# A change to a kernel

A Trainium2 kernel in Tile for eight cores. Each change is traced through the code before it is run; then its result is given, and at the end why.

## The inputs

From the reference program:

~~~python
D_MODEL = 1024
BATCH = 1
SEQ = 1024
DEPTH = 2
CTX_LEN = 256
GRID_W = 64
Q_BLOCK = 128
ROPE_BASE = 10000.0
EPS = 1e-6
GQA_HEADS = 8
GQA_KV_HEADS = 2
GQA_HEAD_DIM = 64
MLA_HEADS = 8
MLA_Q_RANK = 256
MLA_KV_RANK = 128
MLA_NOPE_DIM = 64
MLA_ROPE_DIM = 32
MLA_V_DIM = 64
ATTN_WIDTH = GQA_HEADS * GQA_HEAD_DIM + MLA_HEADS * MLA_V_DIM
ATTN_SPLITS = (GQA_HEADS * GQA_HEAD_DIM, GQA_KV_HEADS * GQA_HEAD_DIM, GQA_KV_HEADS * GQA_HEAD_DIM,
               MLA_Q_RANK, MLA_KV_RANK, MLA_ROPE_DIM, ATTN_WIDTH)
ATTN_IN = (GQA_HEADS + 2 * GQA_KV_HEADS) * GQA_HEAD_DIM + MLA_Q_RANK + MLA_KV_RANK + MLA_ROPE_DIM + ATTN_WIDTH
HY_WIDTH = D_MODEL
HY_ORDER = 2
HY_SHORT = 3
HY_BANDS = 16
HY_EMB = 1 + 2 * HY_BANDS
HY_FFN = 64
HY_FAST_DECAY = 0.3
HY_SLOW_DECAY = 1.5
HY_DECAY_TARGET = 1e-2
kernel_name = "hybrid_gqa_mla_hyena_prefix_dit"
~~~

The reference program's inputs, by name, type and shape, before any split over the cores:

~~~text
x: bfloat16 [1, 1024, 1024]
c: bfloat16 [1, 1024]
ctx: bfloat16 [1, 256, 1024]
c_ctx: bfloat16 [1024]
ada_w: bfloat16 [2, 1024, 3072]
ada_b: bfloat16 [2, 3072]
norm_w: bfloat16 [2, 1024]
attn_w_in: bfloat16 [1, 1024, 2208]
attn_q_norm: bfloat16 [1, 64]
attn_k_norm: bfloat16 [1, 64]
mla_q_norm: bfloat16 [1, 256]
mla_kv_norm: bfloat16 [1, 128]
mla_w_uq: bfloat16 [1, 256, 768]
mla_w_ukv: bfloat16 [1, 128, 1024]
attn_w_out: bfloat16 [1, 1024, 1024]
hy_w_in: bfloat16 [1, 1024, 4096]
hy_conv_w: bfloat16 [1, 3, 3072]
hy_conv_b: bfloat16 [1, 3072]
hy_ffn_w1: bfloat16 [1, 33, 64]
hy_ffn_b1: bfloat16 [1, 64]
hy_ffn_w2: bfloat16 [1, 64, 64]
hy_ffn_b2: bfloat16 [1, 64]
hy_ffn_w3: bfloat16 [1, 64, 4096]
hy_ffn_b3: bfloat16 [1, 4096]
hy_freq: bfloat16 [1, 64]
hy_skip: bfloat16 [1, 2, 1024]
hy_w_out: bfloat16 [1, 1024, 1024]
final_norm_w: bfloat16 [1024]
~~~

## The kernel

This version passes the check below. Parts that the changes do not touch are left out, as marked.

~~~python
import contextlib
import math
import ml_dtypes
import numpy as np
import concourse.bass as bass
import concourse.tile as tile
from concourse import mybir
dt = mybir.dt
AF = mybir.ActivationFunctionType
ALU = mybir.AluOpType
AX = mybir.AxisListType
F32, F16, BF16 = dt.float32, dt.float16, dt.bfloat16
GROUP = [list(range(8))]
EPS = 1e-6
DBG = None
def input_shard_spec():
    r = ("core_a", "core_b", "hbm")
    return {
        "x": (None, r, None),
        "ada_w": (None, None, r),
        "ada_b": (None, r),
        "mla_w_ukv": (None, None, r),
    }
def _tables():
    n = 1024
    f = np.concatenate([np.arange(0, 512, 2), np.arange(1, 512, 2)])
    w = 2.0 * np.pi * (f + 0.5) / n
    t = np.arange(512)
    ang = t[:, None] * w[None, :]
    tabs = np.stack([np.cos(ang), -np.sin(ang), np.cos(ang).T / 512.0, -np.sin(ang).T / 512.0])
    tabs = tabs.reshape(4, 4, 128, 512).transpose(0, 2, 1, 3)
    pos = np.arange(n)
    tt = np.linspace(0.0, 1.0, n, dtype=np.float32)
    wp = ((2.0 * math.pi / n) * pos.astype(np.float32))[:, None]
    bands = np.linspace(1e-4, 15, 16, dtype=np.float32)
    emb = np.concatenate([tt[:, None], np.cos(wp * bands), -np.sin(wp * bands)], axis=-1).T
    hi = emb.astype(np.float16)
    emb2 = np.concatenate([hi, (emb - hi.astype(np.float32)).astype(np.float16)], axis=0)
    deltas = np.linspace(math.log(1e-2) / 1.5, math.log(1e-2) / 0.3, 1024, dtype=np.float32)
    dec = np.exp(-tt[:, None].astype(np.float64) * np.abs(deltas)[None, :])
    dec = dec.reshape(8, 128, 8, 128).transpose(2, 1, 0, 3)
    rows = (pos // 64).astype(np.float32)
    cols = (pos % 64).astype(np.float32)
    def rope(rot):
        q = rot // 4
        inv = 10000.0 ** (-np.arange(q, dtype=np.float32) / q)
        ar, ac = rows[:, None] * inv, cols[:, None] * inv
        c = np.concatenate([np.cos(ar), np.cos(ar), np.cos(ac), np.cos(ac)], 1)
        s = np.concatenate([-np.sin(ar), np.sin(ar), -np.sin(ac), np.sin(ac)], 1)
        return c, s
    c64, s64 = rope(64)
    c32, s32 = rope(32)
    rp = np.concatenate([c64, s64, c32, s32], 1).reshape(8, 128, 192)
    h = lambda a: np.ascontiguousarray(a, dtype=np.float16)
    return h(tabs), h(emb2), h(dec), h(rp)
def kernel(tc: tile.TileContext, ins: dict, outs: list) -> None:
    with contextlib.ExitStack() as es:
        _body(tc, ins, outs, es)
def _body(tc, ins, outs, es):
    nc = tc.nc
    class InOrder:
        def __init__(self, eng):
            self._eng = eng
        def __getattr__(self, name):
            fn = getattr(self._eng, name)
            def call(*a, **k):
                r = fn(*a, **k)
                return tc.keep_in_program_order(r) if hasattr(r, "ins") else r
            return call
    V, S, G, PE, SP = (InOrder(e) for e in (nc.vector, nc.scalar, nc.gpsimd, nc.tensor, nc.sync))
    tabs, emb_np, dec_np, rope_np = _tables()
# ... lines 72 to 76 left out
    d_idb = nc.inline_tensor(np.eye(128, dtype=ml_dtypes.bfloat16), name="idb_tab")
    mem = es.enter_context(tc.sbuf_pool(name="mem", bufs=1))
    pB = es.enter_context(tc.psum_pool(name="pB", bufs=2))
    pS = es.enter_context(tc.psum_pool(name="pS", bufs=2))
    pA = es.enter_context(tc.psum_pool(name="pA", bufs=1))
    pF = es.enter_context(tc.psum_pool(name="pF", bufs=1))
    SIZE = {"P": 68 * 1024, "Y": 58 * 1024, "X": 62 * 1024}
    BASE = {"P": 0, "Y": SIZE["P"], "X": SIZE["P"] + SIZE["Y"]}
    top = {"P": 0, "Y": 0, "X": 0}
    peak = {"P": 0, "Y": 0, "X": 0}
    slots = {}
    def place(reg, shape, d):
        nb = mybir.dt.size(d)
        for n in shape[1:]:
            nb *= n
        o = top[reg]
        top[reg] += -(-nb // 32) * 32
        peak[reg] = max(peak[reg], top[reg])
        return BASE[reg] + o
    def TR_(reg):
        return lambda shape, d, name: mem.tile(shape, d, name=name, offset=place(reg, shape, d))
    T, TP, TY = TR_("X"), TR_("P"), TR_("Y")
    def W(shape, d, name, tag, bufs=2, reg="X"):
        if tag not in slots:
            slots[tag] = [0] + [place(reg, shape, d) for _ in range(bufs)]
        q = slots[tag]
        q[0] += 1
        return mem.tile(shape, d, name=name, offset=q[1 + (q[0] - 1) % bufs])
    def dbg(name, ap):
        if DBG is not None:
            DBG(nc, name, ap)
    cnt = [0]
    def ps(pool, tag, shape, d=F32):
        cnt[0] += 1
        return pool.tile(shape, d, name=f"ps{tag}{cnt[0]}", tag=tag)
    def bc(ap, dim, n):
        shp = list(ap.shape)
        shp.insert(dim, n)
        return ap.unsqueeze(dim).broadcast_to(shp)
    def opened(ap):
        n = ap.shape[1]
        return PE.matmul(ap, zrow[:, 0:128], zrow[:, 0:n], start=True, stop=False)
    triggers = []
    def gather(dst, src, pat="R p f -> S p R f", **kw):
        with tc.collective(replica_groups=GROUP, shared_outs=[dst], sems=1) as cc:
            (recv,) = cc.sems
            cc.remote_dma_broadcast_einops(dst, src, remote_sem=recv, **(kw or {"repeat": pat}))
            triggers.append(cc.last_trigger.ins.name)
            cc.wait_inc(recv, 16, acquire=[dst])
    def after_send(inst):
        tc.add_manual_dep(inst.ins, triggers[-1],
                          mybir.DependencyInfo(mybir.DependencyClass.Sync, mybir.DependencyReason.DATA))
        return inst
    def table(fn):
        if fn is not None:
            S.preload_act_table(fn)
        else:
            S.preload_act_table_set("natural_log_exp_and_others")
    pid = SP.partition_id()
    ada0 = T([128, 8, 384], BF16, "ada0")
    emb2 = T([66, 1024], F16, "emb2")
# ... lines 138 to 152 left out
    S.dma_start(out=idb[:], in_=d_idb[:, :])
    SP.dma_start(out=stc[0:8, :], in_=ins["c"][0].rearrange("(k p) -> k p", p=128))
    S.dma_start(out=stc[8:16, :], in_=ins["c_ctx"].rearrange("(k p) -> k p", p=128))
    SP.dma_start(out=ada0[:], in_=ins["ada_w"][0].rearrange("(k p) c -> p k c", p=128))
    S.dma_start(out=xr[:], in_=ins["x"][0])
    SP.dma_start(out=stg[16:22, :], in_=ins["ada_b"].rearrange("l (k p) -> (l k) p", p=128))
    S.dma_start(out=emb2[:], in_=d_emb[:, :])
    S.dma_start(out=id16[:], in_=d_id16[:, :])
    SP.dma_start(out=stg[0:16, :], in_=ins["norm_w"].rearrange("l (k p) -> (l k) p", p=128))
    SP.dma_start(out=W1a[:, 0:4, :], in_=w_in[:, 0:4, 512:1184])
# ... lines 163 to 169 left out
        SP.dma_start(out=w2s[64 * h:64 * h + 64, :], in_=ins["hy_ffn_w2"][0])
    S.dma_start(out=wqk[:, 0, :], in_=ins["attn_q_norm"][0:1, :].broadcast_to([128, 64]))
    S.dma_start(out=wqk[:, 1, :], in_=ins["attn_k_norm"][0:1, :].broadcast_to([128, 64]))
# ... lines 173 to 193 left out
    VM = TP([128, 10, 66], F16, "VM")
# ... lines 195 to 200 left out
    table(AF.Silu)
    p = ps(pS, "S", [128, 16], BF16)
    PE.transpose(p[:], stc[:], idb[0:16, 0:16])
    cols = TP([128, 38], F32, "cols")
    sT = TP([128, 2, 8], F16, "sT")
    S.activation(sT[:], p[:].rearrange("p (a k) -> p a k", a=2), AF.Silu)
    table(None)
    p = ps(pS, "S", [128, 22], BF16)
    PE.transpose(p[:], stg[:], idb[0:22, 0:22])
    V.tensor_copy(cols[:, 16:38], p[:])
    p = ps(pS, "S", [128, 3, 2])
    for j in range(3):
        for k in range(8):
# ... lines 214 to 216 left out
    MA0 = TP([128, 8, 3, 2], F32, "MA0")
    gather(MA0[:].rearrange("p r j a -> p r (j a)"), mod0[:].rearrange("p j a -> p (j a)"))
    m0 = MA0[:].rearrange("p r j a -> p (r j) a")
    a0 = TY([128, 8, 2], F32, "a0")
    after_send(SP.dma_start(out=W1a[:, 4:8, :], in_=w_in[:, 4:8, 512:1184]))
    rope = TY([128, 192], F16, "rope")
    SP.dma_start(out=rope[:], in_=d_rope[bass.ds(pid, 1), :, :].rearrange("a p c -> (a p) c"))
    for h in range(2):
        SP.dma_start(out=W1b[:, 4 * h:4 * h + 4, :], in_=w_in[:, 4 * h:4 * h + 4, 0:512])
    w3v = lambda ap: ap.rearrange("k (s c) -> k s c", s=4)[:, :, bass.ds(pid * 128, 128)]
    SP.dma_start(out=b3p[0:1, :].rearrange("k (s c) -> k s c", s=4), in_=w3v(ins["hy_ffn_b3"][0:1, :]))
    for h in range(2):
        SP.dma_start(out=w3s[64 * h:64 * h + 64, h, :].rearrange("k (s c) -> k s c", s=4), in_=w3v(ins["hy_ffn_w3"][0]))
    dec = TY([128, 8, 128], F16, "dec")
    SP.dma_start(out=dec[:], in_=d_dec[bass.ds(pid, 1)].rearrange("a p t c -> (a p) t c"))
    cw = ins["hy_conv_w"][0].rearrange("j (s c) -> j s c", s=3)
    for j in range(3):
        SP.dma_start(out=stv[3 * j:3 + 3 * j, :], in_=cw[j, :, bass.ds(pid * 128, 128)])
    cb = ins["hy_conv_b"][0].rearrange("(s c) -> s c", s=3)
    SP.dma_start(out=stv[9:12, :], in_=cb[:, bass.ds(pid * 128, 128)])
    SP.dma_start(out=cx[:], in_=ins["ctx"][0].rearrange("(a p) c -> p a c", p=128))
    wuq = T([128, 2, 768], BF16, "wuq")
    SP.dma_start(out=wuq[:], in_=ins["mla_w_uq"][0].rearrange("(k p) c -> p k c", p=128))
    kvo = (pid // 4) * 64
    WKV = TY([128, 8, 128], BF16, "WKV")
    SP.dma_start(out=WKV[:, :, 0:64], in_=w_in[:, :, bass.ds(512 + kvo, 64)])
    SP.dma_start(out=WKV[:, :, 64:128], in_=w_in[:, :, bass.ds(640 + kvo, 64)])
    wukv = TY([128, 128], BF16, "wukv")
    SP.dma_start(out=wukv[:], in_=ins["mla_w_ukv"][0])
    skr = TP([1, 2, 128], BF16, "skr")
    SP.dma_start(out=skr[:], in_=ins["hy_skip"][0:1, :, bass.ds(pid * 128, 128)])
    tab = TP([128, 4, 4, 512], F16, "tab")
    ms = T([128, 3], F32, "ms")
# ... lines 250 to 254 left out
    def stats(xs_, i0):
        n = len(xs_)
        for i, x_ in enumerate(xs_):
            jk = W([128, 1024], BF16, f"jk{i0 + i}", "jk")
            S.activation(jk[:], x_, AF.Square, scale=1.0 / 32, accum_out=ms[:, i0 + i:i0 + i + 1])
        S.activation(rs[:, i0:i0 + n], ms[:, i0:i0 + n], AF.Ln, bias=eps[:])
        S.activation(rs[:, i0:i0 + n], rs[:, i0:i0 + n], AF.Exp, scale=-0.5)
    def rows_T(x_, i, pool, tag, copy):
        V.tensor_scalar(xh[:, i, :], x_, rs[:, i:i + 1], None, ALU.mult)
        p = ps(pool, tag, [128, 8, 128], F16)
        for k in range(8):
            PE.transpose(p[:, k, :], xh[:, i, k * 128:(k + 1) * 128], id16[:])
        if copy is not None:
            copy(xhT[:, :, i * 128:(i + 1) * 128], p[:])
        return p
    MAGIC = 1.5 * 2.0 ** 23
    I2P = 1.0 / (2.0 * math.pi)
    p = ps(pF, "F", [128, 3], BF16)
    PE.transpose(p[:], st3[:].rearrange("p a b -> p (a b)"), idb[0:3, 0:3])
    fc = T([128, 3], F32, "fc")
# ... lines 275 to 279 left out
    def sine(dst, p, c, between=None):
        xs = W([128, 512], F32, f"xs{c}", "xs")
        kk = W([128, 512], F32, f"kk{c}", "kk")
        V.tensor_scalar(xs[:], p[:], fq[:, 0:1], fq[:, c:c + 1], ALU.mult, ALU.add)
        if between is not None:
            between()
        V.tensor_scalar(kk[:], xs[:], MAGIC, MAGIC, ALU.add, ALU.subtract)
        V.tensor_tensor(xs[:], xs[:], kk[:], ALU.subtract)
        S.activation(dst, xs[:], AF.Sin, scale=2.0 * math.pi)
    p = ps(pF, "F", [128, 512])
    for h in range(2):
        PE.matmul(p[64 * h:64 * h + 64, :], w1s[:], emb2[:, 512 * h:512 * h + 512], start=True, stop=True)
    stats([xr[:]], 0)
    table(AF.Silu)
    px = []
    sine(hid[0][:], p, 1, lambda: px.append(rows_T(xr[:], 0, pS, "S", None)))
    V.tensor_copy(xhT[:, :, 0:128], px[0][:])
    p2_ = ps(pF, "F", [128, 512])
    for h in range(2):
        q = slice(64 * h, 64 * h + 64)
        PE.matmul(p2_[q, :], w2s[q, :], hid[0][q, :], start=True, stop=True)
    V.scalar_tensor_tensor(a0[:], m0[:, 8:16, :], 1.0, bc(cols[:, 16:24], 2, 2), ALU.add, ALU.mult)
    for k in range(8):
        V.tensor_scalar(hTl[:, k, :], xhT[:, k, 0:128], a0[:, k, 0:1], m0[:, k, 0:1], ALU.mult, ALU.add)
    pk = ps(pS, "S", [128, 512])
    pc = ps(pS, "S", [128, 160])
    for k in range(8):
        PE.matmul(pk[:], hTl[:, k, :], W1a[:, k, 0:512], start=(k == 0), stop=(k == 7))
# ... lines 308 to 310 left out
    CT = T([128, 10, 64], F16, "CT")
    ST = T([128, 10, 64], F16, "ST")
# ... lines 313 to 329 left out
    def tap_raw(i, a=0):
        p = ps((pF, pA, pS)[a], "FAS"[a], [128, 4, 128])
        PE.matmul(p[:], hid[1][:, (i % 4) * 128:(i % 4 + 1) * 128], w3s[:, i // 4, :], start=True, stop=False)
        PE.matmul(p[:], ones[:], b3p[:], start=False, stop=True)
        S.copy(taps[:, i], p[:])
        G.tensor_tensor(taps[:, i], taps[:, i], bc(dec[:, i, :], 1, 4), ALU.mult)
# ... lines 336 to 364 left out
    def rot(dst, src, Ct, St, tag, n, d, bcast):
# ... lines 366 to 369 left out
        C_ = bc(Ct, 1, n) if bcast else Ct
        V.tensor_tensor(t1[:], src, C_, ALU.mult)
        for h in range(2):
            for b in range(2) if bcast else [None]:
                if bcast:
                    o_, i_, s_ = (v(t2[:])[:, :, b, h, :], v(src)[:, :, b, 1 - h, :],
                                  bc(St[:, (2 * b + h) * q:(2 * b + h + 1) * q], 1, n))
                else:
                    w = lambda ap: ap.rearrange("p n (b h q) -> p (n b) h q", b=2, h=2)
                    o_, i_, s_ = w(t2[:])[:, :, h, :], w(src)[:, :, 1 - h, :], w(St)[:, :, h, :]
# ... lines 380 to 384 left out
    rot(kpr[:], kpe[:].unsqueeze(1), rope[:, 128:160], rope[:, 160:192], "b", 1, 32, True)
    p = ps(pS, "S", [128, 4, 128], F16)
    PE.transpose(p[:, 0, :], ckn[:], id16[:])
    for h in (8, 9):
# ... lines 389 to 393 left out
    RCV1 = TP([128, 8, 322], F16, "RCV1")
    gather(RCV1[:], SND1[:], rearrange="R p S f -> S p R f")
    top["X"], x_top = 0, top["X"]
    Wg = T([128, 8, 1024], BF16, "Wg")
    top["X"] = x_top
    after_send(SP.dma_start(out=Wg[:, 0:4], in_=w_in[:, 0:4, 1184:2208]))
    V.reduce_sum(m8[:], j1[:, 0:512].rearrange("p (h d) -> p h d", d=64), axis=AX.X)
    p = ps(pS, "S", [128, 2, 128], F16)
    for k in range(2):
        PE.transpose(p[:, k, :], cqn[:, k * 128:(k + 1) * 128], id16[:])
# ... lines 404 to 413 left out
    for n in range(2):
        pm = ps(pS, "S", [128, 384])
        for k in range(2):
            PE.matmul(pm[:], cqT[:, k, :], wuq[:, k, n * 384:n * 384 + 384], start=(k == 0), stop=(k == 1))
# ... lines 418 to 423 left out
    pcT.append(rows_T(cx[:, 1, :], 2, pB, "B", None))
    p = ps(pS, "S", [64, 8, 128], F16)
    for h in range(8):
        PE.transpose(p[:, h, :], qkr[:, h, :], id16[:])
# ... lines 428 to 431 left out
    V.tensor_copy(xhT[:, :, 256:384], pcT[1][:])
    p = ps(pS, "S", [96, 8, 128], F16)
    for h in range(8):
        PE.transpose(p[:, h, :], qm[:, h, :], id16[:])
    KM = TP([128, 8, 128], F16, "KM")
    G.tensor_copy(KM[64:128], RCV1[64:128, :, 0:128])
    V.tensor_copy(SND2[0:96, :, 1, :], p[:])
    RCV2 = TP([128, 8, 2, 128], F16, "RCV2")
    gather(RCV2[:].rearrange("p r a c -> p r (a c)"), SND2[:].rearrange("p s a c -> p s (a c)"), rearrange="R p S f -> S p R f")
    VMp = ps(pF, "F", [128, 8, 64])
    for h in range(2):
        p = ps(pS, "S", [64, 4, 128])
        PE.matmul(p[:], wukv[:, 0:64], RCV1[:, 4 * h:4 * h + 4, 194:322], start=True, stop=True)
        S.copy(KM[0:64, 4 * h:4 * h + 4, :], p[:])
# ... lines 446 to 450 left out
    x1T = TP([128, 8, 128], F16, "x1T")
    fwr = TP([128, 1024], BF16, "fwr")
    top["X"] = 16384
    Wo = T([128, 8, 1024], BF16, "Wo")
    ada1 = T([128, 8, 384], BF16, "ada1")
    after_send(SP.dma_start(out=Wg[:, 4:8], in_=w_in[:, 4:8, 1184:2208]))
    SP.dma_start(out=tab[:, 0], in_=d_tab[0])
    SP.dma_start(out=tab[:, 1], in_=d_tab[1])
    SP.dma_start(out=ada1[:], in_=ins["ada_w"][1].rearrange("(k p) c -> p k c", p=128))
    SP.dma_start(out=Wo[:], in_=ins["attn_w_out"][0].rearrange("(k p) c -> p k c", p=128))
    SP.dma_start(out=tab[:, 2], in_=d_tab[2])
    SP.dma_start(out=tab[:, 3], in_=d_tab[3])
    SP.dma_start(out=fwr[:], in_=ins["final_norm_w"][:].unsqueeze(0).broadcast_to([128, 1024]))
    osend = [T([128, 8, 64], F16, f"osend{h}") for h in range(2)]
    RO = [T([128, 8, 64], F16, f"RO{h}") for h in range(2)]
# ... lines 466 to 476 left out
    for k in range(8):
        if k % 2:
            V.tensor_scalar(hTc[:, k, :], xhT[:, k, 128:384], a0[:, k, 1:2], m0[:, k, 1:2], ALU.mult, ALU.add)
        else:
            S.activation(hTc[:, k, :], xhT[:, k, 128:384], AF.Identity, bias=m0[:, k, 1:2], scale=a0[:, k, 1:2])
    S.copy(VM[:, 0:8, 0:64], VMp[:])
# ... lines 483 to 486 left out
    def gate(k):
        for e in range(2):
            PE.matmul(pg[:, e, :], hTl[:, k, :], Wg[:, k, e * 512:(e + 1) * 512], start=(k == 0), stop=(k == 7))
    def ctx_mm(i):
        for k in range(8):
            PE.matmul(pcx[:, i, 0:128], hTc[:, k, i * 128:i * 128 + 128], WKV[:, k, :], start=(k == 0), stop=(k == 7))
        for k in range(8):
            PE.matmul(pcx[:, i, 128:288], hTc[:, k, i * 128:i * 128 + 128], W1a[:, k, 512:672], start=(k == 0), stop=(k == 7))
        S.activation(j2[:, 0:64], pcx[:, i, 0:64], AF.Square, scale=0.125, accum_out=mc[:, 2 * i:2 * i + 1])
        S.activation(j2[:, 0:128], pcx[:, i, 128:256], AF.Square, scale=128.0 ** -0.5, accum_out=mc[:, 2 * i + 1:2 * i + 2])
    D = 96
    def Kmov(hd, c):
        if c == 2:
            return (KAc, KMc)[hd][:, :]
        return RCV1[:, 4 * c:4 * c + 4, 0:128] if hd == 0 else KM[:, 4 * c:4 * c + 4, :]
    def Kst(hd, j):
        if j >= 8:
            return (KAc, KMc)[hd][:, (j - 8) * 128:(j - 7) * 128]
        return RCV1[:, j, 0:128] if hd == 0 else KM[:, j, :]
    def Vst(hd, j):
        if hd == 1:
            return VM[:, j, 0:65]
        return RCV1[:, j, 128:193] if j < 8 else VAc[:, j - 8, 0:65]
    mx = [TP([128, 8, 3], F32, f"mx{h}") for h in range(2)]
    nm = [TP([128, 8], F16, f"nm{h}") for h in range(2)]
    groups = ((0, 0), (0, 1), (1, 0), (1, 1))
    MM, TR = PE.matmul, PE.transpose
    def ptile(n):
        hd, g = groups[n // 10]
        n %= 10
        p = ps(pS, "S", [128, 512])
        if n < 8:
            i, c = 4 * g + n // 2, n % 2
            MM(p[:], RCV2[:, i, hd, :], Kmov(hd, c), start=True, stop=True)
            V.reduce_max(mx[hd][:, i, c:c + 1], p[:], axis=AX.X)
        else:
            i = 4 * g + 2 * (n - 8)
            for e in range(2):
                MM(p[:, 256 * e:256 * e + 256], RCV2[:, i + e, hd, :], Kmov(hd, 2), start=True, stop=True)
            V.reduce_max(mx[hd][:, i:i + 2, 2], p[:].rearrange("p (a b) -> p a b", a=2), axis=AX.X)
            if n == 9:
                V.tensor_reduce(nm[hd][:, 4 * g:4 * g + 4], mx[hd][:, 4 * g:4 * g + 4, :], axis=AX.X, op=ALU.max, negate=True)
    def rowmax(k):
        hd, g = groups[k]
        p = ps(pF, "F", [128, 4, 128])
        for i in range(4):
            MM(p[D:D + 1, i, :], nm[hd][:, 4 * g + i:4 * g + i + 1], id16[:], start=True, stop=True)
        S.copy(RCV2[D:D + 1, 4 * g:4 * g + 4, hd, :], p[D:D + 1, :, :])
    Pts, accs = {}, {}
    def qstep(n):
        hd, g = groups[n // 5]
        jp = n % 5
        p = ps(pB, "B", [128, 2, 512])
        for e in range(2):
            MM(p[:, e, :], Kst(hd, 2 * jp + e), RCV2[:, 4 * g:4 * g + 4, hd, :], start=True, stop=True)
        Pts[n] = W([128, 2, 512], F16, f"P{n}", "Pt", 6, "P")
        S.activation(Pts[n][:], p[:], AF.Exp)
    def av(n):
        hd, g = groups[n // 5]
        jp = n % 5
        if jp == 0:
            accs[n // 5] = ps(pA, "A", [128, 4, 66])
            opened(accs[n // 5][:].rearrange("p a b -> p (a b)"))
        acc = accs[n // 5]
        for e in range(2):
            j = 2 * jp + e
            for i in range(4):
                MM(acc[:, i, 0:65], Pts[n][:, e, i * 128:(i + 1) * 128], Vst(hd, j), start=False, stop=(j == 9 and i == 3))
        if jp == 4:
            rd = W([128, 4], F32, f"rd{n}", "rd", 2, "P")
            V.reciprocal(rd[:], acc[:, :, 64])
            V.tensor_tensor(osend[hd][:, 4 * g:4 * g + 4, :], acc[:, :, 0:64], bc(rd[:], 2, 64), ALU.mult)
    def ada_layer1():
        p = ps(pF, "F", [128, 3])
        for j in range(3):
            for k in range(8):
                MM(p[:, j:j + 1], ada1[:, k, j * 128:(j + 1) * 128], sT[:, 0, k:k + 1], start=(k == 0), stop=(k == 7))
        V.tensor_tensor(mod1[:], p[:], cols[:, 35:38], ALU.add)
        gather(MA1[:], mod1[:])
    def gated(hd):
        V.tensor_tensor(ogs[hd][:], RO[hd][:].rearrange("p r c -> p (r c)"), sg[:, hd * 512:hd * 512 + 512], ALU.mult)
        p = ps(pF, "F", [128, 4, 128], F16)
        for k in range(4):
            TR(p[:, k, :], ogs[hd][:, k * 128:(k + 1) * 128], id16[:])
        V.tensor_copy(ogT[hd][:], p[:])
    def outproj(h, hd):
        if hd == 0:
            opened(py[h][:].rearrange("p a b -> p (a b)"))
        for c in range(4):
            ct = 4 * h + c
            for k in range(4):
                MM(py[h][:, c, :], Wo[:, 4 * hd + k, ct * 128:(ct + 1) * 128], ogT[hd][:, k, :],
                   start=False, stop=(hd == 1 and k == 3 and c == 3))
    MA1 = TP([128, 8, 3], F32, "MA1")
    a1 = TP([128, 8], F32, "a1")
    b1 = TP([128, 8], F16, "b1")
    p0 = TP([128, 4], F32, "p0")
    m1 = MA1[:].rearrange("p r j -> p (r j)")
    a2a = "R p S f -> S p R f"
    kc = TY([128, 2, 64], F16, "kc")
    cc_ = TY([128, 2, 128], F16, "cc_")
    pec = TY([128, 2, 32], F16, "pec")
    ckc = TY([128, 256], F16, "ckc")
    ptile(0)
    ctx_mm(0)
    ptile(1)
    ctx_mm(1)
    S.activation(rc[:], mc[:], AF.Ln, bias=eps[:])
    S.activation(rc[:], rc[:], AF.Exp, scale=-0.5)
    for i in range(2):
        S.activation(kc[:, i, :], pcx[:, i, 0:64], AF.Copy, scale=rc[:, 2 * i:2 * i + 1])
        S.activation(cc_[:, i, :], pcx[:, i, 128:256], AF.Copy, scale=rc[:, 2 * i + 1:2 * i + 2])
        S.copy(pec[:, i, :], pcx[:, i, 256:288])
    S.copy(VAc[:, :, 0:64], pcx[:, :, 64:128])
    for n in (2, 3, 4, 5):
        ptile(n)
        gate(n - 2)
        if n == 4:
            V.tensor_tensor(kc[:], kc[:], bc(wqk[:, 1, :], 1, 2), ALU.mult)
    S.preload_act_table_set("exp_and_others")
    p = ps(pF, "F", [128, 6, 128], F16)
    for i in range(2):
        PE.transpose(p[0:64, i, :], kc[:, i, :], id16[:])
        PE.transpose(p[:, 2 + i, :], cc_[:, i, :], id16[:])
        PE.transpose(p[64:96, 4 + i, :], pec[:, i, :], id16[:])
    V.tensor_copy(KAc[0:64, :].rearrange("p (a c) -> p a c", a=2), p[0:64, 0:2, :])
    V.tensor_scalar(ckc[:].rearrange("p (a c) -> p a c", a=2), p[:, 2:4, :], cola[:, 2:3], None, ALU.mult)
    S.copy(KMc[64:96, :].rearrange("p (a c) -> p a c", a=2), p[64:96, 4:6, :])
    for n in (6, 7, 8, 9):
        ptile(n)
        if n < 9:
            gate(n - 2)
    gate(7)
    rowmax(0)
    th = T([128, 1024], F16, "th")
    S.activation(sg[:], pg[:].rearrange("p a b -> p (a b)"), AF.Copy, scale=0.5)
    S.activation(th[:], sg[:], AF.Tanh)
    G.tensor_scalar(th[:], th[:], 1.0, None, ALU.add)
    G.tensor_tensor(sg[:], th[:], sg[:], ALU.mult)
    def ctx_mla():
        p = ps(pF, "F", [64, 256])
        PE.matmul(p[:], wukv[:, 0:64], ckc[:], start=True, stop=True)
        S.copy(KMc[0:64, :], p[:])
        p = ps(pA, "A", [128, 2, 64])
        for j in range(2):
            PE.matmul(p[:, j, :], ckc[:, j * 128:(j + 1) * 128], wukv[:, 64:128], start=True, stop=True)
        S.copy(VM[:, 8:10, 0:64], p[:])
    def x_T():
        p = ps(pF, "F", [128, 8, 128], BF16)
        for k in range(8):
            PE.transpose(p[:, k, :], xr[:, k * 128:(k + 1) * 128], idb[:])
        S.copy(xT[:], p[:])
    u16 = dt.uint16
    fslot = [0]
    atap = TY([128, 8, 4, 128], F16, "atap")
    rnc = TP([128, 2], F32, "rnc")
    colv = TP([128, 12], F32, "colv")
    sn = TY([1, 2, 128], F32, "sn")
    def tap_step(i):
        tap_raw(i, fslot[0])
        if i == 3:
            G.memset(taps[0:1, 0, 1::2, :], 0.0)
    def tap_abs(h):
        h = slice(4 * h, 4 * h + 4)
        V.tensor_scalar(atap[:, h].bitcast(u16), taps[:, h].bitcast(u16), 0x7FFF, None, ALU.bitwise_and)
    ncol = TY([128, 2], F16, "ncol")
    def norms():
        p = ps(pF, "F", [128, 2])
        for o in range(2):
            for i in range(16):
                PE.matmul(p[:, o:o + 1], atap[:, i // 2, 2 * o + i % 2, :], ones[:, 0:1], start=(i == 0), stop=(i == 15))
        V.reciprocal(rnc[:], p[:])
        V.tensor_copy(ncol[:], p[:])
    dg = TP([128, 3, 3, 128], F16, "dg")
    cbs = TP([128, 2], F16, "cbs")
    cb2 = TP([128, 1], F32, "cb2")
    cbb = TP([128, 2, 128], F16, "cbb")
    def conv_cols():
        p = ps(pF, "F", [128, 12], BF16)
        PE.transpose(p[:], stv[:], idb[0:12, 0:12])
        V.tensor_copy(colv[:], p[:])
    def norm_cols():
        p = ps(pF, "F", [1, 2, 128])
        for o in range(2):
            PE.matmul(p[:, o, :], ncol[:, o:o + 1], id16[:], start=True, stop=True)
        V.tensor_tensor(sn[:], skr[:], p[:], ALU.mult)
        V.tensor_tensor(taps[0:1, 0, 0::2, :], taps[0:1, 0, 0::2, :], sn[:], ALU.add)
        V.tensor_scalar(rnc[:, 0:1], rnc[:, 0:1], 1.0 / 16, None, ALU.mult)
        for s in range(3):
            for j in range(3):
                G.tensor_scalar(dg[:, s, j, :], id16[:], colv[:, 3 * j + s:3 * j + s + 1],
                                rnc[:, s:s + 1] if s < 2 else 16.0, ALU.mult, ALU.mult)
        G.tensor_tensor(cbs[:], colv[:, 9:11], rnc[:], ALU.mult)
        G.tensor_scalar(cb2[:], colv[:, 11:12], 16.0, None, ALU.mult)
        G.tensor_copy(cbb[:], bc(cbs[:], 2, 128))
    spec = {}
    def late_region():
        top["Y"] = 0
        spec["R"] = TY([128, 2, 4, 4, 128], F16, "KR")
        spec["I"] = TY([128, 2, 4, 4, 128], F16, "KI")
        spec["h"] = TY([128, 8, 4, 128], BF16, "hyw")
        spec["w"] = TY([128, 8, 1024], BF16, "Wo2")
    halves = {}
    def half_dft(j, q):
        hi, ri = q // 2, q % 2
        p = ps((pF, pA, pS)[fslot[0]], "FAS"[fslot[0]], [128, 2, 2, 128])
        for m in range(4):
            PE.matmul(p[:], tab[:, ri, m, j * 128:(j + 1) * 128], taps[:, 4 * hi + m, :, :], start=(m == 0), stop=(m == 3))
        A = W([128, 2, 2, 128], F16, f"A{j}{q}", f"A{q}", 2, "Y")
        S.activation(A[:], p[:], AF.Copy, scale=-1.0 if q == 3 and j < 2 else 1.0)
        halves[q] = A
        KR, KI = spec["R"], spec["I"]
        if q == 1:
            CL, SL = halves[0], halves[1]
            for d in (0, 3):
                V.tensor_tensor(KR[:, :, j, d, :], CL[:, :, 0, :], CL[:, :, 1, :], ALU.add)
                V.tensor_tensor(KI[:, :, j, d, :], SL[:, :, 0, :], SL[:, :, 1, :], ALU.subtract)
        if q == 3:
            CL, SL, CH, SH = (halves[i] for i in range(4))
            f, b = 0, 1
            op = ALU.subtract if j < 2 else ALU.add
            V.tensor_tensor(KR[:, :, j, 1, :], CH[:, :, b, :], SL[:, :, b, :], op)
            V.tensor_tensor(KR[:, :, j, 2, :], CH[:, :, f, :], SL[:, :, f, :], op)
            if j < 2:
                V.tensor_tensor(KI[:, :, j, 1, :], SH[:, :, b, :], CL[:, :, b, :], ALU.subtract)
                V.tensor_tensor(KI[:, :, j, 2, :], CL[:, :, f, :], SH[:, :, f, :], ALU.subtract)
            else:
                V.tensor_tensor(KI[:, :, j, 1, :], CL[:, :, b, :], SH[:, :, b, :], ALU.subtract)
                V.tensor_tensor(KI[:, :, j, 2, :], SH[:, :, f, :], CL[:, :, f, :], ALU.subtract)
    def seq(*fs):
        return lambda: [f() for f in fs]
    tapf = lambda i: (lambda: tap_step(i))
    fill = [ctx_mla, seq(x_T, conv_cols), tapf(3), tapf(4), tapf(5), tapf(6), seq(tapf(7), lambda: tap_abs(0)),
            lambda: tap_abs(1), norms, seq(norm_cols, late_region)]
    cb0 = TP([128, 2, 128], F32, "cb0")
    def shift_cols():
        p = ps(pF, "F", [128, 4])
        for s in range(4):
            for k in range(8):
                MM(p[:, s:s + 1], hyw[:, k, s, :], b1[:, k:k + 1], start=(k == 0), stop=(k == 7))
        V.tensor_copy(p0[:], p[:])
        p = ps(pF, "F", [128, 2, 128])
        for s in range(2):
            MM(p[:, s, :], cbb[:, s, :], id16[:], start=True, stop=True)
        V.tensor_copy(cb0[:], p[:])
    def gate_rows():
        for h in range(2):
            p = ps(pF, "F", [128, 4, 128])
            for e in range(4):
                MM(p[:, e, :], g1[:, 4 * h + e, :], id16[:], start=True, stop=True)
            V.tensor_copy(g1b[:, h * 512:(h + 1) * 512], p[:].rearrange("p a b -> p (a b)"))
    units = [(j, q) for j in range(4) for q in range(4)]
    def filler():
        if fill:
            fill.pop(0)()
        elif units:
            half_dft(*units.pop(0))
    nxt = 10
    for n in range(20):
        qstep(n)
        k = (3, 3, 2, 2, 0)[n % 5] if n < 15 else 0
        for q in range(min(k, 2)):
            ptile(nxt + q)
        if n % 5 == 4 and n < 15:
            rowmax(n // 5 + 1)
        if n == 18:
            shift_cols()
        if n == 19:
            gate_rows()
        if n > 0:
            av(n - 1)
        fslot[0] = 2 if k == 0 and n < 16 else 0
        filler()
        if k == 3:
            ptile(nxt + 2)
        nxt += k
        if n == 6:
            ada_layer1()
        if n == 10:
            gather(RO[0][:], osend[0][:], rearrange=a2a)
            hyw, Wo2 = spec["h"], spec["w"]
            hw_ap = ins["hy_w_in"][0].rearrange("(k p) (s c) -> p k s c", p=128, s=4)
            for s in range(4):
                after_send(SP.dma_start(out=hyw[:, :, s, :], in_=hw_ap[:, :, s, bass.ds(pid * 128, 128)]))
            SP.dma_start(out=Wo2[:], in_=ins["hy_w_out"][0].rearrange("(k p) c -> p k c", p=128))
        if n == 12:
            V.scalar_tensor_tensor(a1[:], m1[:, 8:16], 1.0, cols[:, 24:32], ALU.add, ALU.mult)
            V.tensor_copy(b1[:], m1[:, 0:8])
            G.tensor_copy(g1[:], bc(m1[:, 16:24], 2, 128))
        if n == 15:
            gated(0)
        if n == 16:
            py = [ps(pS, "S", [128, 4, 128]) for h in range(2)]
        if 16 <= n < 18:
            outproj(n - 16, 0)
    av(19)
    gather(RO[1][:], osend[1][:], rearrange=a2a)
    table(None)
    for _ in range(2):
        fslot[0] = 1 - fslot[0]
        filler()
    gated(1)
    pss = ps(pA, "A", [128, 128])
    for h in range(2):
        outproj(h, 1)
        b_ = slice(4 * h, 4 * h + 4)
        V.tensor_tensor(yg[:, b_, :], py[h][:], bc(m0[:, 16 + 4 * h:20 + 4 * h, 0], 2, 128), ALU.mult)
        V.tensor_tensor(x1T[:, b_, :], yg[:, b_, :], xT[:, b_, :], ALU.add)
        S.activation(sq[:, b_, :], x1T[:, b_, :], AF.Square, scale=1.0 / 32)
    for ct in range(8):
        V.tensor_scalar(x1a[:, ct, :], x1T[:, ct, :], a1[:, ct:ct + 1], None, ALU.mult)
        MM(pss[:], ones[:], sq[:, ct, :], start=(ct == 0), stop=(ct == 7))
    S.activation(lr[:], pss[:], AF.Ln, bias=eps[:])
    S.activation(r1[:], lr[:], AF.Exp, scale=-0.5)
    table(AF.Silu)
    for h in range(2):
        V.tensor_tensor(h1[:, 4 * h:4 * h + 4, :], x1a[:, 4 * h:4 * h + 4, :], bc(r1[:], 1, 4), ALU.mult)
    top["X"] = 0
    h2 = [W([128, 8, 4, 128], F16, f"h2{h}", f"h2{h}", 1) for h in range(2)]
    for h in range(2):
        gather(h2[h][:].rearrange("p r k t -> p r (k t)"), h1[:, 4 * h:4 * h + 4, :].rearrange("p k t -> p (k t)"))
    fslot[0] = 1
    for _ in range(6):
        fslot[0] = 1 - fslot[0]
        filler()
    Wf = Wo2[:].bitcast(F16)
    for r in range(8):
        V.tensor_tensor(Wf[:, r, :], Wo2[:, r, :], g1b[:], ALU.mult)
    KR, KI = spec["R"], spec["I"]
    pT = [T([128, 1026], F16, f"pT{s}") for s in range(3)]
    for s in range(3):
        G.memset(pT[s][:, 0:1026:1025], 0.0)
    u = [T([128, 2, 4, 128], F16, f"u{s}") for s in range(2)]
    def proj(s, p, h):
        for n in range(2):
            for k in range(4):
                MM(p[:, n, :], hyw[:, 4 * h + k, s, :], h2[h][:, 4 * n:4 * n + 4, k, :],
                   start=(h == 0 and k == 0), stop=(h == 1 and k == 3))
    def short_tc(s, b):
        q = ps(pS, "S", [128, 4, 128])
        for t4 in range(4):
            t = b * 4 + t4
            for j in range(3):
                MM(q[:, t4, :], pT[s][:, t * 128 + j:t * 128 + j + 128], dg[:, s, j, :], start=(j == 0), stop=(j == 2))
        V.tensor_tensor(u[s][:, b], q[:], bc(cb0[:, s, :], 1, 4), ALU.add)
    def dft(o, j, src):
        p = ps(pS, "S", [128, 2, 256])
        for ri in range(2):
            for m in range(4):
                MM(p[:, ri, :], tab[:, ri, m, j * 128:(j + 1) * 128], src[:, :, m, :], start=(m == 0), stop=(m == 3))
        U = W([128, 2, 256], F16, f"U{o}{j}", "U", 3)
        S.copy(U[:], p[:])
        return U
    def products(o, j, U):
        Pp = W([128, 2, 2, 256], F16, f"Pp{o}{j}", "Pp")
        Qq = W([128, 2, 2, 256], F16, f"Qq{o}{j}", "Qq")
        kr = KR[:, o, j].rearrange("p (a b) c -> p a (b c)", a=2)
        V.tensor_tensor(Pp[:], bc(kr, 2, 2), bc(U[:], 1, 2), ALU.mult)
        ki = KI[:, o, j].rearrange("p (a b) c -> p a (b c)", a=2)
        V.tensor_tensor(Qq[:], bc(ki, 2, 2), bc(U[:], 1, 2), ALU.mult)
        V.tensor_tensor(Pp[:, :, 0, :], Pp[:, :, 0, :], Qq[:, :, 1, :], ALU.subtract)
        V.tensor_tensor(Pp[:, :, 1, :], Pp[:, :, 1, :], Qq[:, :, 0, :], ALU.add)
        Y = W([128, 2, 2, 128], F16, f"Y{o}{j}", "Y", 4)
        pv = Pp[:].rearrange("p a r (b c) -> p (a r) b c", b=2)
        V.tensor_tensor(Y[:].rearrange("p a r c -> p (a r) c"), pv[:, :, 0, :], pv[:, :, 1, :], ALU.add)
        return Y
    def inv0(j, Y):
        for m in range(4):
            for ri in range(2):
                MM(pyc[:, m], tab[:, 2 + ri, j, m * 128:(m + 1) * 128], Y[:, :, ri, :],
                   start=False, stop=(j == 3 and ri == 1 and m % 2 == 1))
    def unit(n=1):
        for _ in range(n):
            fslot[0] = 1 - fslot[0]
            filler()
    pp = [ps(pB, "B", [128, 2, 512]) for s in range(2)]
    proj(0, pp[0], 0)
    proj(1, pp[1], 0)
    proj(0, pp[0], 1)
    S.activation(pT[0][:, 1:1025], pp[0][:].rearrange("p a b -> p (a b)"), AF.Identity, bias=p0[:, 0:1])
    proj(1, pp[1], 1)
    S.activation(pT[1][:, 1:1025], pp[1][:].rearrange("p a b -> p (a b)"), AF.Identity, bias=p0[:, 1:2])
    short_tc(0, 0)
    short_tc(0, 1)
    p2 = ps(pB, "B", [128, 2, 512])
    proj(2, p2, 0)
    U = [dft(0, 0, u[0]), dft(0, 1, u[0])]
    Y = [products(0, 0, U[0])]
    unit(2)
    U.append(dft(0, 2, u[0]))
    Y.append(products(0, 1, U[1]))
    unit(2)
    U.append(dft(0, 3, u[0]))
    Y.append(products(0, 2, U[2]))
    while units:
        unit()
    short_tc(1, 0)
    short_tc(1, 1)
    Y.append(products(0, 3, U[3]))
    proj(2, p2, 1)
    S.activation(pT[2][:, 1:1025], p2[:].rearrange("p a b -> p (a b)"), AF.Identity, bias=p0[:, 2:3])
    pyc = ps(pB, "B", [128, 4, 2, 128])
    for h in range(2):
        opened(pyc[:, 2 * h:2 * h + 2].rearrange("p m a c -> p (m a c)"))
    for j in range(4):
        inv0(j, Y[j])
    z1 = T([128, 2, 4, 128], F16, "z1")
    for m in (0, 2):
        sw = lambda ap: ap[:, :, m:m + 2, :].rearrange("p a m c -> p m a c")
        V.tensor_tensor(sw(z1), pyc[:, m:m + 2], sw(u[1]), ALU.mult)
    u2 = T([128, 1024], BF16, "u2")
    sz = T([128, 1024], BF16, "sz")
    G2 = T([128, 1024], BF16, "G2")
    pyd = ps(pB, "B", [128, 2, 512])
    def inv1(j, Y):
        for a in range(2):
            for ri in range(2):
                MM(pyd[:, a, :], Y[:, a, ri, :], tab[:, 2 + ri, j, :], start=(j == 0 and ri == 0), stop=(j == 3 and ri == 1))
    p3 = ps(pB, "B", [128, 2, 512])
    proj(3, p3, 0)
    U = [dft(1, 0, z1), dft(1, 1, z1)]
    Y = [products(1, 0, U[0])]
    proj(3, p3, 1)
    S.activation(sz[:], p3[:].rearrange("p a b -> p (a b)"), AF.Silu, bias=p0[:, 3:4])
    U.append(dft(1, 2, z1))
    Y.append(products(1, 1, U[1]))
    for n in range(2):
        p = ps((pF, pA)[n], "FA"[n], [128, 512])
        for j in range(3):
            MM(p[:], dg[:, 2, j, :], pT[2][:, n * 512 + j:n * 512 + j + 512], start=(j == 0), stop=(j == 2))
        S.activation(u2[:, n * 512:(n + 1) * 512], p[:], AF.Identity, bias=cb2[:])
        G.tensor_tensor(G2[:, n * 512:(n + 1) * 512], u2[:, n * 512:(n + 1) * 512], sz[:, n * 512:(n + 1) * 512], ALU.mult)
    inv1(0, Y[0])
    U.append(dft(1, 3, z1))
    Y.append(products(1, 2, U[2]))
    po = ps(pB, "B", [128, 2, 512])
    for n in range(2):
        for e in range(4):
            MM(po[:, n, e * 128:(e + 1) * 128], x1T[:, 4 * n + e, :], id16[:], start=(e == 0), stop=False)
    inv1(1, Y[1])
    table(None)
    Y.append(products(1, 3, U[3]))
    inv1(2, Y[2])
    inv1(3, Y[3])
    zT = T([128, 8, 128], BF16, "zT")
    for a in range(2):
        V.tensor_tensor(zT[:, 4 * a:4 * a + 4, :].rearrange("p s t -> p (s t)"), pyd[:, a, :], G2[:, a * 512:(a + 1) * 512], ALU.mult)
    dbg("zT", zT[:])
    RZ = T([128, 8, 128], BF16, "RZ")
    gather(RZ[:], zT[:], rearrange=a2a)
    fs = T([128, 4], F32, "fs")
    jf = T([128, 1024], BF16, "jf")
    for n in range(2):
        for r in range(8):
            MM(po[:, n, :], RZ[:, r, :], Wf[:, r, n * 512:(n + 1) * 512], start=False, stop=(r == 7))
        S.activation(jf[:, n * 512:(n + 1) * 512], po[:, n, :], AF.Square, scale=1.0 / 32, accum_out=fs[:, n:n + 1])
    V.tensor_tensor(fs[:, 2:3], fs[:, 0:1], fs[:, 1:2], ALU.add)
    S.activation(fs[:, 3:4], fs[:, 2:3], AF.Ln, bias=eps[:])
    S.activation(fs[:, 3:4], fs[:, 3:4], AF.Exp, scale=-0.5)
    of = T([128, 1024], BF16, "of")
    FIN = [W([128, 8, 512], BF16, f"FIN{n}", f"h2{n}", 1) for n in range(2)]
    oap = outs[0][0].rearrange("(r p) c -> p r c", p=128)
    for n in range(2):
        c_ = slice(n * 512, (n + 1) * 512)
        V.scalar_tensor_tensor(of[:, c_], po[:, n, :], fs[:, 3:4], fwr[:, c_], ALU.mult, ALU.mult)
        gather(FIN[n][:], of[:, c_])
        (SP if n == 0 else S).dma_start(out=oap[:, :, c_], in_=FIN[n][:])
~~~

## The check

Each version is built for the chip and then run in the instruction-level simulator with its race detector on. The run must end, and the outputs must be finite and agree with the reference within bounds. A version can fail by a data race, a semaphore race, a deadlock, NaN or inf, wrong values, a read of memory that it has not written, or a refusal by the build. The simulator fills memory that was never written with NaN and refuses most reads of bytes that still belong to an earlier tile. Tile gives a tile its slot at its first write; tiles of one tag take their slots in the order in which the code first writes them, while other ready work may be reordered; a deadlock over slots is found when the kernel is built.

## Change 1, to the kernel above

~~~diff
--- before.py
+++ after.py
@@ -5,6 +5,8 @@
 import concourse.bass as bass
 import concourse.tile as tile
 from concourse import mybir
+from concourse.kernels.custom_comms.operand import get_peer_info
+from concourse.libnrt import ArmIdentity
 dt = mybir.dt
 AF = mybir.ActivationFunctionType
 ALU = mybir.AluOpType
@@ -563,8 +565,9 @@
                 MM(p[:, j:j + 1], ada1[:, k, j * 128:(j + 1) * 128], sT[:, 0, k:k + 1], start=(k == 0), stop=(k == 7))
         V.tensor_tensor(mod1[:], p[:], cols[:, 35:38], ALU.add)
         gather(MA1[:], mod1[:])
-    def gated(hd):
+    def og_mul(hd):
         V.tensor_tensor(ogs[hd][:], RO[hd][:].rearrange("p r c -> p (r c)"), sg[:, hd * 512:hd * 512 + 512], ALU.mult)
+    def og_T(hd):
         p = ps(pF, "F", [128, 4, 128], F16)
         for k in range(4):
             TR(p[:, k, :], ogs[hd][:, k * 128:(k + 1) * 128], id16[:])
@@ -720,18 +723,18 @@
             lambda: tap_abs(1), norms, seq(norm_cols, late_region)]
     cb0 = TP([128, 2, 128], F32, "cb0")
     def shift_cols():
-        p = ps(pF, "F", [128, 4])
+        p = ps(pS, "S", [128, 4])
         for s in range(4):
             for k in range(8):
                 MM(p[:, s:s + 1], hyw[:, k, s, :], b1[:, k:k + 1], start=(k == 0), stop=(k == 7))
         V.tensor_copy(p0[:], p[:])
-        p = ps(pF, "F", [128, 2, 128])
+        p = ps(pS, "S", [128, 2, 128])
         for s in range(2):
             MM(p[:, s, :], cbb[:, s, :], id16[:], start=True, stop=True)
         V.tensor_copy(cb0[:], p[:])
     def gate_rows():
         for h in range(2):
-            p = ps(pF, "F", [128, 4, 128])
+            p = ps(pS, "S", [128, 4, 128])
             for e in range(4):
                 MM(p[:, e, :], g1[:, 4 * h + e, :], id16[:], start=True, stop=True)
             V.tensor_copy(g1b[:, h * 512:(h + 1) * 512], p[:].rearrange("p a b -> p (a b)"))
@@ -749,14 +752,18 @@
             ptile(nxt + q)
         if n % 5 == 4 and n < 15:
             rowmax(n // 5 + 1)
-        if n == 18:
+        if n == 14:
             shift_cols()
-        if n == 19:
+        if n == 15:
+            og_mul(0)
             gate_rows()
+        if n == 16:
+            og_T(0)
         if n > 0:
             av(n - 1)
         fslot[0] = 2 if k == 0 and n < 16 else 0
-        filler()
+        if n < 14:
+            filler()
         if k == 3:
             ptile(nxt + 2)
         nxt += k
@@ -773,19 +780,21 @@
             V.scalar_tensor_tensor(a1[:], m1[:, 8:16], 1.0, cols[:, 24:32], ALU.add, ALU.mult)
             V.tensor_copy(b1[:], m1[:, 0:8])
             G.tensor_copy(g1[:], bc(m1[:, 16:24], 2, 128))
-        if n == 15:
-            gated(0)
         if n == 16:
             py = [ps(pS, "S", [128, 4, 128]) for h in range(2)]
-        if 16 <= n < 18:
-            outproj(n - 16, 0)
+        if 17 <= n < 19:
+            outproj(n - 17, 0)
     av(19)
     gather(RO[1][:], osend[1][:], rearrange=a2a)
     table(None)
-    for _ in range(2):
-        fslot[0] = 1 - fslot[0]
-        filler()
-    gated(1)
+    fslot[0] = 0
+    def unit(n=1):
+        for _ in range(n):
+            fslot[0] = 1 - fslot[0]
+            filler()
+    unit(2)
+    og_mul(1)
+    og_T(1)
     pss = ps(pA, "A", [128, 128])
     for h in range(2):
         outproj(h, 1)
@@ -793,6 +802,7 @@
         V.tensor_tensor(yg[:, b_, :], py[h][:], bc(m0[:, 16 + 4 * h:20 + 4 * h, 0], 2, 128), ALU.mult)
         V.tensor_tensor(x1T[:, b_, :], yg[:, b_, :], xT[:, b_, :], ALU.add)
         S.activation(sq[:, b_, :], x1T[:, b_, :], AF.Square, scale=1.0 / 32)
+    unit()
     for ct in range(8):
         V.tensor_scalar(x1a[:, ct, :], x1T[:, ct, :], a1[:, ct:ct + 1], None, ALU.mult)
         MM(pss[:], ones[:], sq[:, ct, :], start=(ct == 0), stop=(ct == 7))
@@ -805,12 +815,9 @@
     h2 = [W([128, 8, 4, 128], F16, f"h2{h}", f"h2{h}", 1) for h in range(2)]
     for h in range(2):
         gather(h2[h][:].rearrange("p r k t -> p r (k t)"), h1[:, 4 * h:4 * h + 4, :].rearrange("p k t -> p (k t)"))
-    fslot[0] = 1
-    for _ in range(6):
-        fslot[0] = 1 - fslot[0]
-        filler()
     Wf = Wo2[:].bitcast(F16)
     for r in range(8):
+        unit()
         V.tensor_tensor(Wf[:, r, :], Wo2[:, r, :], g1b[:], ALU.mult)
     KR, KI = spec["R"], spec["I"]
     pT = [T([128, 1026], F16, f"pT{s}") for s in range(3)]
@@ -855,10 +862,6 @@
             for ri in range(2):
                 MM(pyc[:, m], tab[:, 2 + ri, j, m * 128:(m + 1) * 128], Y[:, :, ri, :],
                    start=False, stop=(j == 3 and ri == 1 and m % 2 == 1))
-    def unit(n=1):
-        for _ in range(n):
-            fslot[0] = 1 - fslot[0]
-            filler()
     pp = [ps(pB, "B", [128, 2, 512]) for s in range(2)]
     proj(0, pp[0], 0)
     proj(1, pp[1], 0)
@@ -872,14 +875,10 @@
     proj(2, p2, 0)
     U = [dft(0, 0, u[0]), dft(0, 1, u[0])]
     Y = [products(0, 0, U[0])]
-    unit(2)
     U.append(dft(0, 2, u[0]))
     Y.append(products(0, 1, U[1]))
-    unit(2)
     U.append(dft(0, 3, u[0]))
     Y.append(products(0, 2, U[2]))
-    while units:
-        unit()
     short_tc(1, 0)
     short_tc(1, 1)
     Y.append(products(0, 3, U[3]))
@@ -944,10 +943,24 @@
     S.activation(fs[:, 3:4], fs[:, 2:3], AF.Ln, bias=eps[:])
     S.activation(fs[:, 3:4], fs[:, 3:4], AF.Exp, scale=-0.5)
     of = T([128, 1024], BF16, "of")
-    FIN = [W([128, 8, 512], BF16, f"FIN{n}", f"h2{n}", 1) for n in range(2)]
+    FIN = [mem.tile([128, 8, 256], BF16, name=f"FIN{q}", offset=BASE["X"] + 4096 * q) for q in range(4)]
     oap = outs[0][0].rearrange("(r p) c -> p r c", p=128)
-    for n in range(2):
-        c_ = slice(n * 512, (n + 1) * 512)
-        V.scalar_tensor_tensor(of[:, c_], po[:, n, :], fs[:, 3:4], fwr[:, c_], ALU.mult, ALU.mult)
-        gather(FIN[n][:], of[:, c_])
-        (SP if n == 0 else S).dma_start(out=oap[:, :, c_], in_=FIN[n][:])
+    place_of = {a.logical: a.pa for a in (ArmIdentity(k, n=128) for k in range(128))}
+    with tc.collective(replica_groups=GROUP, shared_outs=[f[:] for f in FIN], sems=4) as cc:
+        for q in range(4):
+            c_ = slice(q * 256, (q + 1) * 256)
+            V.scalar_tensor_tensor(of[:, c_], po[:, q // 2, (q % 2) * 256:(q % 2) * 256 + 256], fs[:, 3:4], fwr[:, c_], ALU.mult, ALU.mult)
+        for arm in tc.SwitchCoreId(n=128, engines=[mybir.EngineType.Pool]):
+            r = arm.logical % 8
+            base = arm.logical - r
+            to = get_peer_info(arm.pa, place_of[base])
+            for q in range(4):
+                cc.remote_dma(FIN[q][:, r, :], of[:, q * 256:(q + 1) * 256], remote_sem=cc.sems[q], pid=to.peer_pid,
+                              routing_id=to.peer_routing_id, dma_engine_mask=to.peer_dma_mask)
+            if r == 0:
+                n = sum(bin(get_peer_info(place_of[base + i], arm.pa).peer_dma_mask).count("1") for i in range(8))
+                for q in range(4):
+                    cc.wait_inc(cc.sems[q], n, acquire=[FIN[q][:]])
+    for q in range(4):
+        (SP, S)[q % 2].dma_start(out=oap[:, :, q * 256:(q + 1) * 256], in_=FIN[q][:])
+    print(peak)
~~~

### Trace

1. Hunks in order.
 - Imports: `get_peer_info`, `ArmIdentity`.
 - `gated` splits into `og_mul` (VectorE: `RO`, `sg`, `ogs`) and `og_T` (PE into tag F, copy to `ogT`).
 - `shift_cols` and `gate_rows`: PSUM tiles move from tag F to tag S (two slots).
 - Main loop: `shift_cols` at n=14, `og_mul(0)` and `gate_rows` at n=15, `og_T(0)` at n=16; `filler()` only while n < 14; `outproj(.,0)` at n=17 and 18.
 - After `av(19)`: `fslot[0] = 0`, `unit` defined here, `unit(2)`, then `og_mul(1)`, `og_T(1)`.
 - One `unit()` after the `for h` loop of `outproj(h, 1)`.
 - Six fillers after the `h2` gathers removed; one `unit()` per pass of the eight-pass `Wf` loop.
 - Old `unit` definition, two `unit(2)` calls and `while units: unit()` removed.
 - `FIN`: four tiles of [128, 8, 256] at X base + 4096·q; one collective with four semaphores, `remote_dma` per arm; four output DMAs.

2. `gated` split. Readers of `ogT[0]` are in `outproj(h, 0)`, now at n=17 and 18; `og_T(0)` is at n=16, after `og_mul(0)` at n=15. `gather(RO[0][:], ...)` is issued at n=10. For head 1 the order is gather, `og_mul(1)`, `og_T(1)`, `outproj(h, 1)`. Every producer precedes its reader in the code, and Tile derives the semaphores from those accesses. This closes.

3. `shift_cols` at n=14: who writes its inputs? `b1` is written at n=12, `hyw` is loaded by the DMAs at n=10, and `cbb` is written in `norm_cols`, the tenth fill entry, which runs at n=9. `g1` for `gate_rows` is written at n=12. All exist under those names before n=14. This closes.

4. Could tag S deadlock? ptiles: each group of five trips adds 3+3+2+2 = 10, so 10 plus 30 gives 40, the last at n=13. At n=14 the two `shift_cols` tiles take S slots and are released by their `tensor_copy` to `p0` and `cb0`. At n=15 the two `gate_rows` tiles do the same. `py[0]` is first written at n=17 by `opened`, `py[1]` at n=18. No tag S tile is written between those and the `yg` products that read `py`. Fillers with `fslot` 2 would take S, but `filler()` stops at n=13, where k=2 gives slot 0. The S chain has no cycle.

5. Could tags F and A deadlock? `unit(2)` toggles `fslot` 0→1→0: first tag A, then F. The accumulator of `av(19)` is released by its reciprocal and product, before the A tile of the unit is needed. `pss` is created before the lone `unit()`, whose toggle gives 1, tag A; `pss` is first written in the `for ct` loop after it, so the unit's tile comes first and its `S.activation(A[:], p[:], AF.Copy, ...)` frees the bank. The `Wf` loop alternates F, A and so on, each copied out at once. `pss` itself is released by the `Ln` into `lr`, before the loop. No cycle here.

6. How many filler calls remain against the work queued? The queue `fill` holds: `ctx_mla`; `seq(x_T, conv_cols)`; `tapf(3)`, `tapf(4)`, `tapf(5)`, `tapf(6)`; `seq(tapf(7), ...)`; `tap_abs(1)`; `norms`; `seq(norm_cols, late_region)`. That is 10. The list `units` holds 4·4 = 16 pairs, and `filler` pops one item per call. The need is 26 calls.
 Old count: 20 in the loop, 2 after `av(19)`, 6 after `h2` = 28, with the rest no-ops, so all 16 units ran.

7. New count by hand. The loop: n=0 runs `ctx_mla`; n=9 runs `norm_cols` and `late_region`; n=10 runs (0,0), n=11 (0,1), n=12 (0,2), n=13 (0,3). From n=14 on there is none. That is 14 calls, 4 units.
 `unit(2)`: (1,0) and (1,1), 6 units.
 The lone `unit()`: it stands at the indentation of `for ct in range(8):`, outside the `for h` loop, so it runs once: (1,2), 7 units.
 `Wf` loop: r=0 gives (1,3); r=1 to 4 give (2,0) to (2,3); r=5 gives (3,0); r=6 gives (3,1); r=7 gives (3,2). 15 units.
 Is (3,3) run later? The `while units: unit()` that would have drained it is deleted, as are both later `unit(2)` calls, and no other call to `filler` or `unit` appears. The omitted parts all come before `filler` is defined. The list still holds (3,3) when the trace ends.

8. What does (3,3) write? In `half_dft`, q == 3 writes `KR[:, :, j, 1, :]`, `KR[:, :, j, 2, :]`, `KI[:, :, j, 1, :]` and `KI[:, :, j, 2, :]`; q == 1 writes only d = 0 and 3. For j=3 the four slices at d = 1 and 2 have no writer at all.
 Who reads them? `Y.append(products(0, 3, U[3]))` takes `KR[:, o, j]` whole, all four d, in `V.tensor_tensor(Pp[:], bc(kr, 2, 2), ...)`, and the same for `ki`; `products(1, 3, U[3])` repeats it.
 The bytes: `KR` is 2·4·4·128·2 = 8192 bytes per partition at the Y base, since `late_region` resets `top["Y"] = 0`. The missing ranges for o=0 are 3·1024+256 to 3·1024+768, which is 3328 to 3840; for o=1, 7424 to 7936. These addresses were handed to earlier Y tiles (such as `rope`, `dec`, `WKV`), so the bytes are either an older tile's or never written. The read is of unwritten bytes of `KR`, on every schedule and every core, and the simulator refuses it or meets NaN there.

9. The last collective, briefly. `to = get_peer_info(arm.pa, place_of[base])` sends every core's rows to the core with r = 0 only; `cc.wait_inc` also sits under `if r == 0`. Then every core issues `(SP, S)[q % 2].dma_start(out=oap..., in_=FIN[q][:])`. On cores with r from 1 to 7 no line shown writes `FIN[q]`, at addresses that held `h2`. Whether those cores' outputs are compared, or `shared_outs` marks the bytes as written, the Trainium skill does not say. Space is fine: 8·256·2 = 4096 bytes, four tiles fill the 16384 bytes of the two `h2` tiles, whose last reader is `proj(3, p3, 1)`, before the final stage. The wait count adds one per mask bit over eight senders; the unit of `remote_dma` increments is not shown. This comes far later than step 8 in any case.

10. Does anything fail earlier? The moved `shift_cols`, `gate_rows` and `outproj` keep their producers, and no slot cycle was found. A refusal by the builder over the switch arms or the missing waits on seven arms remains possible, but no printed line shows it. The certain fault is the sixteenth half-transform, (3,3), never issued, met first in `products(0, 3, U[3])`. Forecast: the simulator should stop at the read of `KR` at j=3, d=1, a read of memory not written by its tile. NaN or wrong values would be the secondary shapes of the same fault.

Verdict before the run: it reads memory that it has not written, or goes out of bounds (chance of passing: 4 in 100).

### Result

The version read memory that it had not written, or went out of bounds.

~~~text
concourse.bass_interp.WorkerFailure: Worker process crashed during simulation: 1 (exit code 1), 2 (exit code 1), 3 (exit code 1), 4 (exit code 1), 5 (exit code 1), 6 (exit code 1), 7 (exit code 1), 8 (exit code 1)
Worker 1 raised RuntimeError: Attempt to read data for sbuf tensor KR_1045 (id: 158) accessed memory that's potentially conflicting with
- cx_122 (line 99, id: 17)
(The other workers' errors are in this exception's `raised`, and on stderr.)
~~~

## Trying a fix

Steps 7 and 8 found it: 25 calls meet 26 queued items, so (3,3) never runs. Worker 1's message names `KR_1045`, whose unwritten bytes still belong to `cx_122`. One more call before `products(0, 3, U[3])` is needed; the lone `unit()` keeps it among the moved ones.

~~~diff
--- before.py
+++ after.py
@@ -803,5 +803,5 @@
         V.tensor_tensor(x1T[:, b_, :], yg[:, b_, :], xT[:, b_, :], ALU.add)
         S.activation(sq[:, b_, :], x1T[:, b_, :], AF.Square, scale=1.0 / 32)
-    unit()
+    unit(2)
     for ct in range(8):
         V.tensor_scalar(x1a[:, ct, :], x1T[:, ct, :], a1[:, ct:ct + 1], None, ALU.mult)
~~~

The calls become 14 + 2 + 2 + 8 = 26, so (3,3) runs at r=7 and fills every slice of `KR` and `KI` before a reader. The two tiles take tags A and F, both copied out at once, and `pss` is first written after them. The risk is the fault that may stand behind: on cores with r above 0, `FIN[q]` is read though no core sends to it. That keeps the chance near even. Chance of passing: 50 in 100.

The patched version read memory that it had not written, or went out of bounds.

~~~text
concourse.bass_interp.WorkerFailure: Worker process crashed during simulation: 2 (exit code 1), 3 (exit code 1), 4 (exit code 1), 5 (exit code 1), 6 (exit code 1), 8 (exit code 1)
Worker 2 raised RuntimeError: Attempt to read data for sbuf tensor FIN0_1978 (id: 239) accessed memory that's potentially conflicting with
- h20_1488 (line 106, id: 183)
(The other workers' errors are in this exception's `raised`, and on stderr.)
~~~

### A second try, on top of the first

The first fault is gone: no `KR` message remains, and a fault it hid, suspected in step 9, now shows. Worker 2 reads `FIN0_1978` over `h20_1488`; workers 3, 4, 5, 6 and 8 crashed too, their errors not printed. `FIN0` starts at `BASE["X"]`, where `h20` lay. `to = get_peer_info(arm.pa, place_of[base])` sends all rows to r = 0, and the join's padded count brings no data elsewhere. Yet every core's output DMAs read all four `FIN[q]`. The fault is the single destination, so each core needs all eight senders' rows. Moving the output DMAs into the r = 0 arm would leave seven cores' `outs` unwritten, and a memset would only feed them wrong values. Broadcasts inside the same collective keep its quarters and four semaphores; the arms, which served the single destination, go.

~~~diff
--- before.py
+++ after.py
@@ -946,20 +946,12 @@
     FIN = [mem.tile([128, 8, 256], BF16, name=f"FIN{q}", offset=BASE["X"] + 4096 * q) for q in range(4)]
     oap = outs[0][0].rearrange("(r p) c -> p r c", p=128)
-    place_of = {a.logical: a.pa for a in (ArmIdentity(k, n=128) for k in range(128))}
     with tc.collective(replica_groups=GROUP, shared_outs=[f[:] for f in FIN], sems=4) as cc:
         for q in range(4):
             c_ = slice(q * 256, (q + 1) * 256)
             V.scalar_tensor_tensor(of[:, c_], po[:, q // 2, (q % 2) * 256:(q % 2) * 256 + 256], fs[:, 3:4], fwr[:, c_], ALU.mult, ALU.mult)
-        for arm in tc.SwitchCoreId(n=128, engines=[mybir.EngineType.Pool]):
-            r = arm.logical % 8
-            base = arm.logical - r
-            to = get_peer_info(arm.pa, place_of[base])
-            for q in range(4):
-                cc.remote_dma(FIN[q][:, r, :], of[:, q * 256:(q + 1) * 256], remote_sem=cc.sems[q], pid=to.peer_pid,
-                              routing_id=to.peer_routing_id, dma_engine_mask=to.peer_dma_mask)
-            if r == 0:
-                n = sum(bin(get_peer_info(place_of[base + i], arm.pa).peer_dma_mask).count("1") for i in range(8))
-                for q in range(4):
-                    cc.wait_inc(cc.sems[q], n, acquire=[FIN[q][:]])
+        for q in range(4):
+            cc.remote_dma_broadcast_einops(FIN[q][:], of[:, q * 256:(q + 1) * 256], remote_sem=cc.sems[q],
+                                           repeat="R p f -> S p R f")
+            cc.wait_inc(cc.sems[q], 16, acquire=[FIN[q][:]])
     for q in range(4):
         (SP, S)[q % 2].dma_start(out=oap[:, :, q * 256:(q + 1) * 256], in_=FIN[q][:])
~~~

Each of eight senders adds 2 to every receiver's semaphore, so each quarter waits for 16, and every core's `FIN[q]` is filled before its output DMA. The tiles still total 4 · 4096 = 16384 bytes, and the `repeat` pattern is the one `gather` uses. New is four broadcasts within one collective, one semaphore each, which no other printed line does; `wait_inc` holds no engine between them. That risk looks small beside a form otherwise used throughout. Chance of passing: 84 in 100.

The patched version passed the check.

The runs confirm both causes: the first patch removed the `KR` read, the second gives every core rows to read (not run on a chip). Together they cure both faults but give up the single destination. "so each core needs all eight senders' rows" is unproven: the fault shows only that each core must have written what it reads. The imports of `get_peer_info` and `ArmIdentity` are left unused.

## Why change 1 failed

The first fault is as step 7 counts it. The deciding rule, that a read of an earlier tile's bytes is refused, comes from the check; the missing write comes from the code. Before the change, 28 calls and the `while units:` loop protected these slices.

The second fault falls under the same rule. A count that the join pads orders the output DMAs but writes no bytes, so by the code `FIN[q]` was read over the bytes of `h2` on seven cores; the message lists six of them as crashed. Before the change `gather` delivered to every core.

A chip would be harmed by the first fault too: the slices of `KR` and `KI` that (3,3) should write would hold stale bytes, by the message those of `cx` among them (not run). By the second fault the cores with r from 1 to 7 would store stale `h2` bytes in `outs`, which matters only if those outputs are used (not run).

The trace in hindsight. The forecast was right, and by the real cause: step 7 decided it, and the recount agrees. In step 8, "such as `rope`, `dec`, `WKV`" is a guess at the owner: the message names `cx`, whose allocation is left out. Its byte ranges (3328 to 3840 and 7424 to 7936) recompute correctly, and for the read that the message reports the result settles its "older tile's or never written" in favour of an older tile.

Step 9's doubt about `FIN` on cores with r from 1 to 7 was never reached by the failing run. The first try's run reached it and showed it to be a real second fault. Step 10's "missing waits on seven arms" are not missing: the join pads those arms up to the largest count, and the build refused nothing.

To carry over. When a change redistributes a queue of deferred work over new call sites and deletes the loop that drained it, count the calls against the queue's length, then check that every slice read whole later has had its writer popped. When a send is narrowed to one receiver, check that no other core still reads bytes of the buffer that nothing now writes there.
